# A change to a kernel

A Trainium2 kernel in raw Bass. Each change is traced through the code before it is run; then its result is given, and at the end why.

## The inputs

From the reference program:

~~~python
D_MODEL = 1024
BATCH = 1
SEQ = 1024
DEPTH = 1
DEC_BATCH = 1
DEC_SEQ = 64
PAST_LEN = 1024
CHUNK = 64
Q_BLOCK = 128
H_A = 8
DH_A = 64
H_B = 4
DH_B = 64
DV_B = 2 * DH_B
W_A = H_A * DH_A
W_B = H_B * DV_B
D_FF = 2816
CONV_W = 3
EPS = 1e-6
LAYER_IDX = 1
LAMBDA_INIT = 0.8 - 0.6 * math.exp(-0.3 * (LAYER_IDX - 1))
ALIBI_SLOPES = np.array([2.0 ** (-8.0 * (i + 1) / H_B) for i in range(H_B)], dtype=np.float32)
SPLIT_POINTS = [W_A, 2 * W_A, 3 * W_A, 3 * W_A + H_A,
                3 * W_A + H_A + W_B, 3 * W_A + H_A + 2 * W_B, 3 * W_A + H_A + 3 * W_B,
                3 * W_A + H_A + 3 * W_B + D_MODEL]
N_IN = 3 * W_A + H_A + 3 * W_B + 2 * D_MODEL
kernel_name = 'hybrid_fox_diff_convffn_stream_step'
_drawn_inputs = setup_inputs
def setup_inputs(seed: int = 0) -> dict:
    key = jax.random.key(seed)
    keys = jax.random.split(key, 28)
    def n(i, shape, scale):
        return scale * jax.random.normal(keys[i], shape, jnp.float32)
    return {
        'x_prompt': n(0, (BATCH, SEQ, D_MODEL), 1.0),
        'x_sample': n(1, (DEC_BATCH, DEC_SEQ, D_MODEL), 1.0),
        'cache_a_k': n(2, (DEC_BATCH, PAST_LEN, H_A, DH_A), 1.0),
        'cache_a_v': n(3, (DEC_BATCH, PAST_LEN, H_A, DH_A), 1.0),
        'cache_a_logf': jax.nn.log_sigmoid(2.0 + n(4, (DEC_BATCH, PAST_LEN, H_A), 1.0)),
        'cache_b_k': n(5, (DEC_BATCH, PAST_LEN, H_B, 2, DH_B), 1.0),
        'cache_b_v': n(6, (DEC_BATCH, PAST_LEN, H_B, DV_B), 1.0),
        'state_ffn_conv': n(7, (DEC_BATCH, CONV_W - 1, 2 * D_FF), 1.0),
        'g_attn': 1.0 + n(8, (D_MODEL,), 0.1),
        'w_in': n(9, (D_MODEL, N_IN), D_MODEL ** -0.5),
        'b_f': 2.0 + n(10, (H_A,), 0.5),
        'qn_a': 1.0 + n(11, (DH_A,), 0.1),
        'kn_a': 1.0 + n(12, (DH_A,), 0.1),
        'qn_b': 1.0 + n(13, (DH_B,), 0.1),
        'kn_b': 1.0 + n(14, (DH_B,), 0.1),
        'lambda_q1': n(15, (DH_B,), 0.1),
        'lambda_k1': n(16, (DH_B,), 0.1),
        'lambda_q2': n(17, (DH_B,), 0.1),
        'lambda_k2': n(18, (DH_B,), 0.1),
        'subln_b': 1.0 + n(19, (DV_B,), 0.1),
        'w_oa': n(20, (W_A, D_MODEL), W_A ** -0.5),
        'w_ob': n(21, (W_B, D_MODEL), W_B ** -0.5),
        'w_out': n(22, (D_MODEL, D_MODEL), D_MODEL ** -0.5),
        'g_ffn': 1.0 + n(23, (D_MODEL,), 0.1),
        'w_up': n(24, (D_MODEL, 2 * D_FF), D_MODEL ** -0.5),
        'conv_w': n(25, (CONV_W, 2 * D_FF), CONV_W ** -0.5),
        'conv_b': n(26, (2 * D_FF,), 0.01),
        'w_down': n(27, (D_FF, D_MODEL), D_FF ** -0.5),
    }
def setup_inputs(seed=0):
    import zlib
    import numpy as np
    out = dict(_drawn_inputs(seed))
    spreads = {}
    factors = {'cache_a_logf': 4.407, 'qn_a': 3.28, 'lambda_k2': 4.028, 'conv_b': 8.0}
    for name, (base, spread) in spreads.items():
        noise = np.random.default_rng([zlib.crc32(name.encode()), seed]).standard_normal(out[name].shape)
        drawn = base * np.exp(spread * noise) if base else spread * noise
        out[name] = __import__('jax').numpy.asarray(drawn.astype(out[name].dtype))
    for name, factor in factors.items():
        out[name] = (out[name] * factor).astype(out[name].dtype)
    return out
~~~

## The kernel

This version passes the check below. Parts that the changes do not touch are left out, as marked.

~~~python
import math
from contextlib import ExitStack
import concourse.bass as bass
from concourse import mybir
F32 = mybir.dt.float32
F32R = mybir.dt.float32r
F16 = mybir.dt.float16
BF16 = mybir.dt.bfloat16
I32 = mybir.dt.int32
ALU = mybir.AluOpType
ACT = mybir.ActivationFunctionType
AX = mybir.AxisListType.X
P = 128
D = 1024
T_P = 1024
T_S = 64
T = T_P + T_S
PAST = 1024
KB = D // P
DH = 64
H_A = 8
W_A = 512
# ... lines 23 to 29 left out
EXPONENT = 0x7F800000
ONE_EXP = 1 << 23
NT = 9
CHUNKS = [(0, 364), (364, 364), (728, 360)]
Z_QA, Z_KA, Z_VA, Z_F = 0, W_A, 2 * W_A, 3 * W_A
Z_QB = 3 * W_A + H_A
Z_KB, Z_VB = Z_QB + W_B, Z_QB + 2 * W_B
Z_G = Z_QB + 3 * W_B
UNITS = 8
# ... lines 39 to 56 stand in the diff
                 (2, 0): ["G12"], "end": ["OT0", "OT1", "OT2"]}
    at_once = {"CS0": [("CB",)]}
    then = {"CS0": [("VC",)], **({"KT2": [("H", "FIRST")], "VT2": [("ROOT",)]} if nxt else {})}
    later = {"VS0": [("VB",)], **({"V2": [("VA",)], "VT2": [("RD",)], "G02": [("SCALE",)], "KT2": [("L", "FIRST")]} if nxt else {})}
    for a, b in WEIGHTS_AFTER[nxt].items():
        then[a] = then.get(a, []) + [("H", b)]
        later[a] = later.get(a, []) + [("L", b)]
    acts, pending = [], []
# ... lines 65 to 70 stand in the diff
            pending.extend(later.get(n, []))
    def act_flush():
        plan.extend(acts)
# ... lines 74 to 137 left out
    assert not pending and not acts
    return plan
# ... lines 140 to 145 stand in the diff
        if it[0] == "J":
            job[it[1]] = len(job) + 1
# ... lines 148 to 163 left out
def build(nc, ins, outs):
# ... lines 165 to 169 left out
    w_in_v = w_in.rearrange("(k p) n -> p k n", p=P)
# ... lines 171 to 182 left out
    def alloc(stack):
        return (lambda n, s, d=F32: stack.enter_context(nc.sbuf_tensor(n, s, d)),
                lambda n, s: stack.enter_context(nc.psum_tensor(n, s, F32)))
    sb, pb = alloc(ctx)
# ... lines 187 to 191 left out
    gain_attn, gain_ffn = vecs[:, 264:272], vecs[:, 272:280]
# ... lines 193 to 213 left out
    bf_t = small[0:H_A, 36:37]
    one_t = small[:, 40:41]
    ones_b = sb("ones_b", [P, P], BF16)
    peak_b = sb("peak_b", [P, 4], BF16)
    f_scl = sb("f_scl", [P, 32])
    f_top, f_scale, f_next, f_inv = (f_scl[:, 2 * i:2 * i + 2] for i in range(4))
# ... lines 220 to 225 stand in the diff
    psT = pb("psT", [P, 2 * 512])
    psO = pb("psO", [P, 512])
    TGROUPS = [range(0, 3), range(3, 6), range(6, 9)]
    ring_u = [banks[0], banks[1], psS[:, 0:512], psS[:, 512:1024], psS[:, 1024:1536], psO]
    ring_d = [banks[0], banks[1], psO]
# ... lines 231 to 242 stand in the diff
    xT = sb1("xT", [P, KB, T])
    sq1 = [sb1(f"sq1_{i}", [P, T]) for i in range(2)]
    rstd1 = sb1("rstd1", [P, T])
# ... lines 246 to 254 left out
    sb1b, _ = alloc(s1b)
    fz = sb1b("fz", [H_A, T])
# ... lines 257 to 263 left out
    sb2, _ = alloc(s2)
# ... lines 265 to 271 left out
    zq, zk, zv = (sb2(n, [P, T]) for n in ("zq", "zk", "zv"))
# ... lines 273 to 283 left out
    gate_st = [zv, sqq]
# ... lines 285 to 288 left out
    sb3, _ = alloc(s3)
# ... lines 290 to 293 left out
    sb3r, _ = alloc(s3r)
# ... lines 295 to 297 left out
    sb3m, _ = alloc(s3m)
    ms = [sb3m(f"m_{'hl'[h]}", [P, KB, T], F32R) for h in range(2)]
    s3o = ExitStack()
    sb3o, _ = alloc(s3o)
# ... lines 302 to 306 left out
    sb4, _ = alloc(s4)
# ... lines 308 to 319 left out
    sb5, _ = alloc(s5)
# ... lines 321 to 331 left out
    s5.close()
    s3.close()
    names = ("ld_vec ld_x0 ld_x1 ld_xs ld_small ld_clog lf_out c_out x_out "
             "idt cst dst msk vecT vecD xT_f xT_e sq_d ms_f sqrt1 xh_s xl_s xh_d pool1 "
             "fz_e fchain lf_d csum_d clT_f clT_e lfT_f lfT_e lam_v lam_a small_d vpad "
             "wraw_s wh_d wl_d pj_f pj_d kcl_d s_f s_d p_d rd_d cb_d t_f th_d tl_d av_f o_d om_d "
             "rs_d of_d sq_rt rt_d norm_d sph_d spl_d vch_d vcl_d dch st_v st_k st_g0 st_g1 st_o ld_vc ld_kc ld_cum "
# ... lines 339 to 345 stand in the diff
            return
        e.wait_ge(S[name], value)
    def hold(e, name, value, own):
# ... lines 349 to 355 left out
    J_PRO, J_UNIT = len(JOBS1), len(INDEX["A", True][0])
    assert J_UNIT % 2 == 0 and J_UNIT == len(INDEX["B", True][0])
    J1 = {n: i + 1 for i, n in enumerate(JOBS1)}
    def bank_of(idx, U):
        return banks[(idx - 1 + (0 if U is None else J_PRO)) % 2]
    class Unit:
        def __init__(self, u, kind, nxt):
            self.u, self.kind, self.nxt = u, kind, nxt
            self.plan = PLANS[kind, nxt]
            self.job, self.item, self.exp, self.grp = INDEX[kind, nxt]
# ... lines 366 to 371 stand in the diff
        def turn(self, i):
            return TILES.index(i) % 2
        def buffer(self, i, m):
            return (self.grp[i, m] - 1) % 2
        def turned(self, i, m):
            b = 512 * self.buffer(i, m) if i <= 3 else 0
            return psT[:, b:1024]
        def turned_after(self, i, m):
# ... lines 380 to 385 stand in the diff
        with e.Fori(0, 3) as u:
            body(Unit(u, "A", True))
# ... lines 388 to 391 left out
    block = ctx.enter_context(nc.Block())
    @block.sync
    def _(sp):
        sp.dma_start(x_tm[0:T_S, 8, :], x_s[0]).then_inc(S["ld_xs"], 16)
        for h in range(2):
# ... lines 397 to 416 stand in the diff
            sp.wait_ge(S["rt_o"], n * 16 + 16)
            for x, dst in enumerate((sqq, sqk)):
                for h in range(2):
# ... lines 420 to 425 stand in the diff
                return w_in_v[:, :, at:at + P]
            lo = base - first * P
            view = w_in_v[:, :, lo % P:lo % P + (5128 - lo % P) // P * P].rearrange("p k (u c) -> u p k c", c=P)
            return view[u + lo // P]
        def body(U):
# ... lines 431 to 445 stand in the diff
        ob = w_ob.rearrange("(k p) (i s c) -> i s p k c", p=P, c=P, s=2)
        wo = w_out.rearrange("(k p) (i s c) -> i s p k c", p=P, c=P, s=2)
        for s in range(2):
            sp.dma_start(wraw3[s][:, 0:4, :], oa[0][s]).then_inc(S[f"w3_s{s}"], 16)
            sp.dma_start(wraw3[s][:, 4:8, :], ob[0][s]).then_inc(S[f"w3_s{s}"], 16)
# ... lines 451 to 459 left out
        base, f0 = 8, 0
# ... lines 461 to 597 left out
        for name, value in (("lf_out", 32), ("st_v", 32 * 8), ("st_k", 32 * 8), ("edge_o", 32),
                            ("y_o0", 128), ("y_o1", 128)):
            pool.wait_ge(S[name], value)
    @block.tensor
    def _(pe):
        def mm(out, w, x, first, last, **kw):
            return pe.matmul(out, w, x, start=first, stop=last, **kw)
        def split_product(out, ws, xs, kblocks, tok, lo=0, hi=None):
            steps = [(k, ab) for k in kblocks for ab in PASSES]
# ... lines 607 to 612 left out
        def square_sums(k):
            pe.wait_ge(S["sq_d"], k + 1)
            if k == 0:
                pe.wait_ge(S["cst"], 1)
# ... lines 617 to 622 stand in the diff
            for part, (t0, t1, out) in enumerate(((0, 4, psT[:, 0:512]), (4, 8, psT[:, 512:1024]), (8, 9, psO[:, 0:T_S]))):
                wait(pe, "xT_e", 3 * (k - 1) + part + 1)
# ... lines 625 to 640 left out
        pe.wait_ge(S["ld_clog"], 16)
# ... lines 642 to 647 stand in the diff
            c0, m = CHUNKS[c]
            return split_product(bank[:, 0:m], wsp[slot], xn, range(KB), slice(c0, c0 + m), lo, hi)
        def transposed(bank, src, tiles, tail_rows=T_S):
# ... lines 651 to 654 left out
        def job(name, n, idx, base_of, U=None, lo=0, hi=None):
            bank = bank_of(idx, U)
            if lo == 0:
                wait(pe, "pj_d", n - 2)
                for x in range(2):
                    if idx - 2 == (J1 if U is None else U.job).get(f"KC{x}"):
                        pe.wait_ge(S["kcl_d"], (0 if U is None else U.u * 2 + 2) + x + 1)
# ... lines 662 to 668 stand in the diff
                if hi is not None:
                    return
            elif kind in ("SQ", "SK"):
                pe.wait_ge(S["pj_d"], base_of(f"{kind[1]}{c}"))
# ... lines 673 to 700 left out
            r.then_inc(S["pj_f"], 1)
        for it in PROLOGUE_PLAN:
            if isinstance(it, str):
                if it == "F0":
# ... lines 705 to 710 stand in the diff
                            r = proj(first6[n], 1, slot, n % 3, 3 * k, 3 * k + 3)
                            if k == KB - 1:
                                r.then_inc(S["pj_f"], 1)
                elif J1[it] > 6:
                    job(it, J1[it], J1[it], lambda name: J1[name])
                if it == "V0":
                    pe.wait_ge(S["lf_d"], 1)
                    for t in range(NT):
# ... lines 719 to 728 stand in the diff
                    job(it[1], U.j0 + idx, idx, lambda name: U.j0 + U.job[name], U, lo, hi)
                    begun = it[1] if it[0] == "HALF" else None
                elif it[0] == "S":
# ... lines 732 to 742 left out
                    src, at, q0 = (ks, k0, P * i) if i < 8 else (kcs, k0, T - P) if k0 < PAST else (ks, T_P, T - P)
# ... lines 744 to 755 left out
                elif it[0] == "T":
# ... lines 757 to 764 left out
                    src, out = sc[U.turn(i)][m], U.turned(i, m)
                    if i == 8:
                        pe.sem_inc(S["hold_pe"], 1)
                        for kb in range(8):
                            pe.transpose(psT[:, DH * kb:DH * kb + DH], src[DH:P, P * kb:P * kb + P], ident[DH:P, DH:P])
                        r = pe.transpose(psT[0:T_S, 512:512 + DH], src[DH:P, T_P:T], ident[DH:P, DH:P])
                    else:
# ... lines 772 to 780 stand in the diff
                    if U.grp[i, m] > 1:
                        pe.wait_ge(S["o_d"], g - 1)
# ... lines 783 to 791 left out
                    for tb, (src, kb, nk) in enumerate(parts):
                        last = tb == len(parts) - 1
                        q = slice(wq * tb, wq * tb + wq)
# ... lines 795 to 800 stand in the diff
            for k in range(4):
# ... lines 802 to 805 left out
        def merge(i):
            for s in range(2):
# ... lines 808 to 813 left out
                for c, (c0, m) in enumerate(CHUNKS):
# ... lines 815 to 818 left out
                    tok = slice(c0, c0 + m)
# ... lines 820 to 928 left out
    def _(act):
        def copy(out, in_, **kw):
            return act.activation(out, in_, ACT.Copy, **kw)
        act.wait_ge(S["idt"], 2)
# ... lines 933 to 957 stand in the diff
            if k == 3:
                act.wait_ge(S["clT_f"], 1)
                copy(clog[:], psT[0:H_A, 0:PAST]).then_inc(S["clT_e"], 1)
        def evacuate(name, n, idx, base_of, U=None):
            bank = first6[idx - 1] if U is None and idx <= 6 else bank_of(idx, U)
            kind, c = name[:-1], int(name[-1])
# ... lines 964 to 975 stand in the diff
                    if U is None:
                        act.wait_ge(S["x_out"], 16 * KB)
                        act.wait_ge(S["xl_s"], KB)
                    else:
                        act.wait_ge(S["spl_d"], U.u * 3 + 3)
                        if kind == "Q":
# ... lines 982 to 993 stand in the diff
            elif kind in ("VT", "KT"):
                dst = v_tm if kind == "VT" else k_tm
                if c == 0 and U is not None:
# ... lines 997 to 1010 left out
            elif kind == "KC":
                if U is not None:
                    act.wait_ge(S["s_f"], U.s0 + U.item[8, 2, 1])
                r = copy(kcs[0][:, 512 * c:512 * c + 512], bank[:])
            elif kind in ("G0", "G1"):
                g = int(kind[1])
                if c == 0 and not U.nxt:
# ... lines 1018 to 1024 stand in the diff
                    act.wait_ge(S["iv_d"], U.u + 1)
                by, by_8 = (o_inv, c_inv) if U.kind == "A" else (sub_inv[:, 0:1], sub_inv[:, 1:2])
                whole = (3 if c < 2 else 2) * P
                dst = oT_st if U.nxt else o_all[:, UNITS - 1, :]
# ... lines 1029 to 1032 left out
        def norm_roots(U=None):
            act.wait_ge(S["ms_i"], 16 if U is None else U.u * 16 + 32)
            act.activation(root[:], meansq[:], ACT.Sqrt, bias=eps_t).then_inc(S["sq_rt"], 1)
        def split_qkv(U=None, parts=(0, 1, 2)):
# ... lines 1037 to 1058 left out
        for it in PROLOGUE_PLAN:
# ... lines 1060 to 1065 left out
            elif it[0] == "FORGET":
                act.wait_ge(S["lam_v"], 3)
                act.activation(lamt[:, 130:132], lamt[:, 128:130], ACT.Exp).then_inc(S["lam_a"], 1)
                act.wait_ge(S["pj_d"], J1["F2"])
                act.activation(fa[:], fz[:], ACT.Abs).then_inc(S["fz_e"], 1)
                act.wait_ge(S["fz_e"], 1)
                act.activation(fa[:], fa[:], ACT.Exp, scale=-1.0).then_inc(S["fz_e"], 1)
# ... lines 1073 to 1082 stand in the diff
                split_qkv(parts=it[1:])
        def body(U):
            u = U.u
            for it in U.plan:
# ... lines 1087 to 1112 left out
                elif it[0] == "SQO":
# ... lines 1114 to 1118 left out
                    else:
                        act.wait_ge(S["om_d"], g - 1 + (u * 9 - 36))
                    act.activation(junk[:], o_tm[:, i, :], ACT.Square, scale=c_inv if i == 8 else o_inv,
                                   accum_out=sumsq[:, i:i + 1]).then_inc(S["om_d"], 1)
                elif it[0] == "H":
# ... lines 1124 to 1130 stand in the diff
                    split_qkv(U, it[1:])
                    if 2 in it[1:] and U.kind == "A" and U.next_kind == "B":
                        act.wait_ge(S["dst"], 1)
                        act.activation(dist, dist_i, ACT.Abs).then_inc(S["dst_a"], 1)
# ... lines 1135 to 1142 left out
        last = J_PRO + 7 * J_UNIT
# ... lines 1144 to 1199 left out
        act.sem_inc(S["yT_free"], 3)
# ... lines 1201 to 1203 left out
        for gi, ng in enumerate(GROUPS):
# ... lines 1205 to 1241 left out
            def down(i):
                for s in range(2):
# ... lines 1244 to 1251 left out
                    if final:
                        wait(act, f"y_o{s}", i * 32)
                        for part in range(3):
                            act.wait_ge(S["yT_f"], i * 6 + (3 * s + part + 1))
                            bank = (psT[:, 0:512], psT[:, 512:1024], psS[:, 0:512])[part]
# ... lines 1257 to 1273 left out
    def _(dve):
# ... lines 1275 to 1281 left out
        def rest(out, in_, high):
            return dve.tensor_tensor(out, in_, high_of(high), ALU.subtract)
# ... lines 1284 to 1299 stand in the diff
        dve.tensor_scalar(sub_g, sub_g, 1.0 - LAMBDA_INIT, None, ALU.mult).then_inc(S["small_d"], 1)
        dve.tensor_tensor(lamt[:, 0:DH], lamv[:, 0, :], lamv[:, 1, :], ALU.mult).then_inc(S["lam_v"], 1)
        dve.tensor_tensor(lamt[:, DH:2 * DH], lamv[:, 2, :], lamv[:, 3, :], ALU.mult).then_inc(S["lam_v"], 1)
        dve.wait_ge(S["lam_v"], 2)
        dve.tensor_reduce(out=lamt[:, 128:130], in_=lamt[:, 0:128].rearrange("p (a d) -> p a d", a=2),
# ... lines 1305 to 1317 stand in the diff
        for k in range(1, KB):
            if k >= 2:
# ... lines 1320 to 1325 stand in the diff
            dve.reciprocal(root[:], root[:]).then_inc(S["rt_d"], 1)
        def normalize(U=None):
            kind = "A" if U is None else U.next_kind
            dve.wait_ge(S["rt_i"], 64 if U is None else U.u * 64 + 128)
# ... lines 1330 to 1332 left out
        def split_qkv(U=None, parts=(0, 1, 2)):
# ... lines 1334 to 1341 left out
        def scale_of(found, scale, inverse, n0, p_inverse):
            top = scl[:, 1:2]
# ... lines 1344 to 1352 left out
        def peak_of_v(U=None):
# ... lines 1354 to 1356 left out
        def scale_v(U=None):
# ... lines 1358 to 1364 left out
        for it in PROLOGUE_PLAN:
# ... lines 1366 to 1368 left out
            elif it[0] == "FORGET":
# ... lines 1370 to 1386 left out
                dve.tensor_tensor_scan(csum[:, 0, 0:T_P], fones[:, 0:T_P], logf[:, 0:T_P], 0.0,
                                       ALU.mult, ALU.add).then_inc(S["csum_d"], 1)
                dve.tensor_tensor_scan(csum[:, 1, 0:PAST], fones[:, 0:PAST], clog[:], 0.0,
                                       ALU.mult, ALU.add).then_inc(S["csum_d"], 1)
                dve.wait_ge(S["csum_d"], 2)
# ... lines 1392 to 1405 stand in the diff
                normalize()
            elif it[0] == "SPLIT":
                split_qkv(parts=it[1:])
        def body(U):
# ... lines 1410 to 1412 left out
            for it in U.plan:
                if it[0] == "J" and it[1][:2] == "KC":
                    idx = U.job[it[1]]
                    cached_k_low(U.j0 + idx, bank_of(idx, U), int(it[1][2]))
                elif it[0] == "GS":
# ... lines 1418 to 1423 stand in the diff
                    dve.tensor_scalar(dist, dist, 0.25, None, ALU.mult).then_inc(S["dch"], 1)
                    n_link += 1
                    dve.wait_ge(S["dch"], links + n_link)
                elif it[0] == "CA":
                    dve.wait_ge(S["ld_vc"], u * 16 + 16)
                    dve.tensor_reduce(out=scl[:, 4:5], in_=vc_raw.rearrange("p t c -> p (t c)"), axis=AX, op=ALU.max,
                                      apply_absolute_value=True)
                    dve.tensor_reduce(out=scl[:, 5:6], in_=v_tm[:, 8, :], axis=AX, op=ALU.max,
                                      apply_absolute_value=True).then_inc(S["cm_d"], 1)
                    dve.wait_ge(S["cm_d"], u + 1)
                    dve.tensor_tensor(c_peak, scl[:, 4:5], scl[:, 5:6], ALU.max).then_inc(S["ca_d"], 1)
                elif it[0] == "CB":
                    dve.wait_ge(S["pj_d"], U.j0 + U.job["CS0"])
                    scale_of("cb2_d", c_scale, c_inv, u * 8 + 4, p_inv_b if U.kind == "B" else 1.0 / P_SCALE)
                elif it[0] == "VC":
# ... lines 1439 to 1444 stand in the diff
                    scale_v(U)
# ... lines 1446 to 1491 left out
                elif it[0] == "AV":
# ... lines 1493 to 1495 left out
                    if U.grp[i, m] == 1 and (not isinstance(u, int) or u > 0):
                        dve.wait_ge(S["pj_f"], U.j0)
                    w = DH if U.kind == "A" else P
                    rows_o = slice(DH, P) if i == 8 else slice(0, P)
                    dve.tensor_reduce(out=o_tm[rows_o, i, w * m:w * m + w],
# ... lines 1501 to 1507 stand in the diff
                    normalize(U)
                elif it[0] == "SPLIT":
# ... lines 1510 to 1581 left out
        def up_scale(s, found, steps, bank):
            power_scale(found, steps, f_top[:, s:s + 1], f_scale[:, s:s + 1], f_next[:, s:s + 1], bank[:, s:s + 1], "fs_d")
        def up_low(s):
            scaled_rest(w_f[s][1], wraw3[s][:], f_scale[:, s:s + 1], w_f[s][0]).then_inc(S["w3l"], 1)
# ... lines 1586 to 1592 stand in the diff
            for c, (c0, m) in enumerate(CHUNKS):
# ... lines 1594 to 1600 left out
                r = dve.tensor_reduce(out=x_peaks[:, j:j + 1], in_=x1[:, fb, c0:c0 + m], axis=AX, op=ALU.max,
                                      apply_absolute_value=True)
# ... lines 1603 to 1608 left out
            else:
                if fb == KB - 1:
# ... lines 1611 to 1616 left out
                    dve.tensor_reduce(out=peak_b[:, 2:3], in_=x_peaks[:], axis=AX, op=ALU.max,
                                      apply_absolute_value=True).then_inc(S["fp_d"], 1)
                    power_scale(3, 0, x_top, x_scale, x_inv, psS[:, 2:3], "xs_d")
                    dve.wait_ge(S["xs_d"], 3)
                    dve.tensor_scalar(x_gain, gain_ffn, x_scale, None, ALU.mult).then_inc(S["xs_d"], 1)
# ... lines 1622 to 1749 left out
def kernel(**inputs):
# ... lines 1751 to 1756 left out
    for name in _INS:
        a = _np.ascontiguousarray(inputs[name])
        arrays[f"in_{name}"] = a
        ins.append(nc.dram_tensor(f"in_{name}", a.shape, _mybir.dt.from_np(a.dtype), kind="ExternalInput").ap())
    for i, shape in enumerate(_OUTS):
        outs.append(nc.dram_tensor(f"out_{i}", shape, _mybir.dt.float32, kind="ExternalOutput").ap())
# ... lines 1763 to 1765 left out
~~~

## The check

Each version is built for the chip and then run in the instruction-level simulator with its race detector on. The run must end, and the outputs must be finite and agree with the reference within bounds. A version can fail by a data race, a semaphore race, a deadlock, NaN or inf, wrong values, a read of memory that it has not written, or a refusal by the build. The simulator fills memory that was never written with NaN and refuses most reads of bytes that still belong to an earlier tile.

## Change 1, to the kernel above

~~~diff
--- before.py
+++ after.py
@@ -39,18 +39,22 @@
 TILES = [7, 6, 5, 8, 4, 3, 2, 1, 0]
 GROUPS = [6, 6, 5, 5]
 PASSES = [(0, 0), (0, 1), (1, 0)]
-PROLOGUE_PLAN = ["F0", "F1", "F2", ("W", "K"), "Q0", "Q1", "Q2", ("FORGET",), ("W", "V"), "K0", "K1", "K2",
+PROLOGUE_PLAN = ["F0", "F1", "F2", ("W", "K"), "Q0", "Q1", "Q2", ("W", "V"), ("FORGET",), "K0", "K1", "K2",
                  "SQ0", "SQ1", "SQ2", "SK0", "SK1", "SK2", "KC0", "KC1", "V0", "V1", ("NORM",), "V2", ("VA",), "VT0", "VT1",
-                 "VT2", "VS0", ("VB",), ("SCALE",), "KT0", "KT1", "KT2", ("SPLIT", 0, 1),
-                 ("WFIRST",), ("SPLIT", 2)]
+                 "VT2", "VS0", ("VB",), ("SCALE",), ("WA", 0), ("WA", 1), "KT0", "KT1", "KT2", ("WP", 3), ("WS", 3),
+                 ("SPLIT", 0, 1), ("WFIRST",), ("SPLIT", 2)]
 PROLOGUE_JOBS = [x for x in PROLOGUE_PLAN if isinstance(x, str)]
-PROLOGUE_BLOCKS = {"F": (1, 1), "Q": (2, 0), "K": (3, 1), "V": (4, 0)}
+PROLOGUE_BLOCKS = {"F": (1, 1, 1), "Q": (2, 0, 0), "K": (3, 1, 2), "V": (4, 0, 3), "FIRST": (5, 0, 0)}
+BATCHES = {"late": (0, 2), "early": (2, 5)}
 def unit_plan(kind, nxt):
     if nxt:
-        slots = {"first": ["Q0"], "second": ["Q1"], "third": ["Q2"], (0, 0): ["V0"], (0, 1): ["SQ0"], (1, 0): ["V1"],
-                 (1, 1): ["CS0", "SQ1"], (2, 0): ["V2"], (2, 1): ["SQ2"], (3, 0): ["K0"], (3, 1): ["K1", "SK0"],
-                 (4, 0): ["K2", "SK1"], (4, 1): ["SK2", "VT0"], (5, 0): ["VT1", "VT2"], (5, 1): ["G00"], (6, 0): ["VS0"],
-                 (6, 1): ["G01"], (7, 0): ["G02"], (7, 1): ["KC0"], (8, 0): ["G10", "KC1", "KT0", "KT1", "KT2"], (8, 1): ["G11"],
+        slots = {"first": [("WA", 2), "Q0"], "second": [("WA", 3), "Q1"], "third": [("WA", 4), "Q2"],
+                 (0, 0): ["V0", ("WP", 0), ("WS", 0)], (0, 1): ["SQ0"], (1, 0): ["V1"],
+                 (1, 1): ["CS0", "SQ1"], (2, 0): ["V2"], (2, 1): ["SQ2"],
+                 (3, 0): ["K0"], (3, 1): ["K1", "SK0"], (4, 0): ["K2", "SK1"],
+                 (4, 1): ["SK2", "VT0"], (5, 0): ["VT1", "VT2"], (5, 1): ["G00"], (6, 0): ["VS0"],
+                 (6, 1): ["G01"], (7, 0): ["G02"], (7, 1): ["KC0", ("WA", 0)],
+                 (8, 0): [("WA", 1), "G10", ("WP", 1), ("WS", 1), "KC1", "KT0", "KT1", "KT2"], (8, 1): ["G11"],
                  "end": [ "G12", "OT0", "OT1", "OT2"]}
     else:
         slots = {"first": ["G00"], "second": ["G01"], "third": ["G02"], (0, 0): ["G10"], (1, 0): ["G11"], (1, 1): ["CS0"],
@@ -65,6 +69,9 @@
     plan = [("GS",)]
     def jobs(slot):
         for n in slots.get(slot, []):
+            if isinstance(n, tuple):
+                plan.append(n)
+                continue
             plan.append(("J", n))
             plan.extend(at_once.get(n, []))
             acts.extend(then.get(n, []))
@@ -140,6 +147,8 @@
 WEIGHTS_AFTER = {True: {"Q0": "V", "V1": "K", "K2": "G0", "G01": "G1"}, False: {"G00": "G1"}}
 BLOCKS = {True: ["Q", "V", "K", "G0", "G1"], False: ["G0", "G1"]}
 SLOT = {"FIRST": 0, "Q": 0, "V": 1, "K": 0, "G0": 0, "G1": 1}
+HOME = {"FIRST": 0, "Q": 0, "V": 1, "K": 2, "G0": 3, "G1": 4}
+LAST_HOME = {"G0": 0, "G1": 1}
 def plan_index(plan):
     job, item, exp, grp = {}, {}, {}, {}
     for it in plan:
@@ -220,6 +229,11 @@
     x_top, x_scale, x_inv = (f_scl[:, 8 + i:9 + i] for i in range(3))
     x_gain = f_scl[:, 16:24]
     x_peaks = sb("x_peaks", [P, 3 * KB])
+    w_scl = sb("w_scl", [P, 40])
+    w_top, w_scale, w_inv, w_more = (w_scl[:, 6 * i:6 * i + 6] for i in range(4))
+    gain_in = w_scl[:, 24:32]
+    last_inv = w_scl[:, 32:34]
+    peak_w = sb("peak_w", [P, 8], BF16)
     xact = ExitStack()
     banks = [pb(f"bank{i}", [P, 512]) for i in range(2)]
     psS = pb("psS", [P, 3 * 512])
@@ -231,12 +245,14 @@
     first6 = [banks[0], banks[1], psS[:, 0:512], psS[:, 512:1024], psS[:, 1024:1536], psO]
     three = [psS[:, 512 * c:512 * c + CHUNKS[c][1]] for c in range(3)]
     sb_n, _ = alloc(xact)
-    xn = [sb_n("xn_hi", [P, KB, T], F32R), sb_n("xn_lo", [P, KB, T], F32R)]
-    wraw = sb_n("wraw", [P, KB, P])
-    wsp = [[sb_n(f"w_{'hl'[h]}{s}", [P, KB, P], F32R) for h in range(2)] for s in range(2)]
+    xn = [sb_n("xn_hi", [P, KB, T], F16), sb_n("xn_lo", [P, KB, T], F16)]
+    wraw_0 = sb_n("wraw_0", [P, KB, P])
+    wsp = [[sb_n(f"w_{'hl'[h]}{s}", [P, KB, P], F16) for h in range(2)] for s in range(2)]
     ident_r = sb_n("ident_r", [P, P], F32R)
     mask_r = sb_n("mask_r", [P, P], F32R)
     half_ones = sb_n("half_ones", [P, P])
+    wraw = [wraw_0[:]] + [sb_n(f"wraw_{i}", [P, KB, P])[:] for i in range(1, 5)]
+    sb_n("room", [P, KB * T - 2 * KB * P])
     s1 = ExitStack()
     sb1, _ = alloc(s1)
     x_tm = sb1("x_tm", [P, NT, D])
@@ -339,7 +355,7 @@
              "w3_s0 w3_s1 w3h w3l ld_o oh_d ol_d mg_f mg_d ld_g gmul m_h m_l ld_xi0 ld_xi1 wo_f x1_d sq4_d sq4h sq4l "
              "ms4_f sqrt4 x2h x2l on4 ones_d up_f up_free u_free edge_d edge_o edgeT_f edgeT_e ct_a c1_d silu_d gm_d gh_d gl_free dn_f dn_free "
              "hold_pe cm_d ssq_d va_d vb_d ca_d cb2_d scd iv_d spb_d "
-             "fp_d fp_f fs_d fi_d xp_d xs_d onb dst_a dst_m idr ms_o ms_i rt_o rt_i state_d yT_f yT_free y_o0 y_o1 pads hold_dve hold_pool dchain").split()
+             "wa_d wp_f ws_d gp_d gp_f gs_d gh2_d fp_d fp_f fs_d fi_d xp_d xs_d onb dst_a dst_m idr ms_o ms_i rt_o rt_i state_d yT_f yT_free y_o0 y_o1 pads hold_dve hold_pool dchain").split()
     S = {n: sem(n) for n in names}
     def wait(e, name, value):
         if isinstance(value, int) and value <= 0:
@@ -366,6 +382,7 @@
             self.next_kind = None if not nxt else ("B" if kind == "B" or (isinstance(u, int) and u == 3) else "A")
             self.j0 = u * J_UNIT + J_PRO
             self.w0 = u * 5 + 4
+            self.home = HOME if nxt else LAST_HOME
             self.s0 = u * ITEMS
             self.p0 = u * 18
             self.g0 = u * 18 if kind == "A" else u * 9 + 36
@@ -380,6 +397,10 @@
             g = self.grp[i, m]
             before = {n: t for t, n in self.grp.items()}.get(g - 1)
             return 2 if i <= 3 and before[0] <= 3 else 1
+        def batch(self, late):
+            return self.u * 2 + (4 + late)
+        def scaled(self, name):
+            return self.batch(1 if name == "FIRST" else 0 if self.nxt and name != "V" else -1)
         def block(self, name):
             return self.w0 + (6 if name == "FIRST" else BLOCKS[self.nxt].index(name) + 1)
     def units(e, body):
@@ -397,20 +418,17 @@
             half = slice(D // 2 * h, D // 2 * (h + 1))
             sp.dma_start(x_tm[:, 0:8, half], x_p.rearrange("o (t p) d -> (o p) t d", p=P)[:, :, half]
                          ).then_inc(S[f"ld_x{h}"], 16)
-        def load_w(dst, b, src):
-            wait(sp, "wl_d", b - 1)
-            sp.dma_start(dst, src).then_inc(S["wraw_s"], 16)
-        for n, c in enumerate([Z_F, Z_QA, Z_KA, Z_VA]):
-            load_w(wraw[:], n + 1, w_in_v[:, :, c:c + P])
-        def spread_roots(count, n, meanwhile=None):
+        def load_w(home, src):
+            sp.dma_start(wraw[home], src).then_inc(S["wraw_s"], 16)
+        for name, c in (("F", Z_F), ("Q", Z_QA), ("K", Z_KA), ("V", Z_VA)):
+            load_w(PROLOGUE_BLOCKS[name][2], w_in_v[:, :, c:c + P])
+        def spread_roots(count, n):
             sp.wait_ge(S["pj_d"], count)
             sp.dma_start(ms_scr[0:2], sqq[0:2, :]).then_inc(S["ms_o"], 16)
             sp.dma_start(ms_scr[2:4], sqk[0:2, :]).then_inc(S["ms_o"], 16)
             sp.wait_ge(S["ms_o"], n * 32 + 32)
             sp.dma_start(meansq[:], ms_scr.rearrange("r t -> (r t)").rearrange("(p c) -> p c", p=P)
                          ).then_inc(S["ms_i"], 16)
-            if meanwhile:
-                load_w(*meanwhile)
             sp.wait_ge(S["rt_d"], n + 1)
             sp.dma_start(rt_scr.rearrange("r t -> (r t)").rearrange("(p c) -> p c", p=P), root[:]
                          ).then_inc(S["rt_o"], 16)
@@ -420,6 +438,7 @@
                     sp.dma_start(dst[DH * h:DH * h + DH, :], rt_scr[2 * x + h:2 * x + h + 1].broadcast_to([DH, T])
                                  ).then_inc(S["rt_i"], 16)
         spread_roots(J1["SK2"], 0)
+        sp.wait_ge(S["wl_d"], 4)
         def cols(base, first, u):
             if isinstance(u, int):
                 at = base + (u - first) * P
@@ -431,15 +450,15 @@
             if U.nxt:
                 to_b = U.next_kind == "B"
                 for name, base in zip("QVK", (Z_QB, Z_VB, Z_KB) if to_b else (Z_QA, Z_VA, Z_KA)):
-                    load_w(wraw[:], U.block(name),
-                           cols(base, 4 if to_b else 0, U.u + 1))
+                    if name != "Q":
+                        sp.wait_ge(S["wl_d"], U.block(name) - 5)
+                    load_w(U.home[name], cols(base, 4 if to_b else 0, U.u + 1))
             gv = w_in_v[:, :, Z_G:].rearrange("p k (u g c) -> u g p k c", g=2, c=P)
-            load_w(wraw[:], U.block("G0"), gv[U.u][0])
-            last = (wraw[:], U.block("G1"), gv[U.u][1])
+            for g, name in enumerate(("G0", "G1")):
+                sp.wait_ge(S["wl_d"], U.block(name) - 5)
+                load_w(U.home[name], gv[U.u][g])
             if U.nxt:
-                spread_roots(U.j0 + U.job["SK2"], U.u + 1, last)
-            else:
-                load_w(*last)
+                spread_roots(U.j0 + U.job["SK2"], U.u + 1)
         units(sp, body)
         wait(sp, "pj_f", J_PRO + 7 * J_UNIT + INDEX["B", False][0]["G12"])
         oa = w_oa.rearrange("(k p) (i s c) -> i s p k c", p=P, c=P, s=2)
@@ -617,6 +636,9 @@
             for c, (c0, n) in enumerate(CHUNKS):
                 r = mm(three[c], all_ones[:], sq1[k % 2][:, c0:c0 + n], k == 0, k == KB - 1)
             r.then_inc(S["ms_f"], 1)
+        def spread_weights(out, found, lo, hi):
+            pe.wait_ge(S["wa_d"], found)
+            mm(out[:, 0:hi - lo], ones_b[:], peak_w[:, lo:hi], True, True).then_inc(S["wp_f"], 1)
         for k in range(KB):
             if k % (KB // 2) == 0:
                 pe.wait_ge(S[f"ld_x{k // (KB // 2)}"], 16)
@@ -642,6 +664,10 @@
         for t in range(8):
             r = pe.transpose(psT[0:H_A, P * t:P * t + P], clog_tm[:, t, :], ident[:])
         r.then_inc(S["clT_f"], 1)
+        pe.wait_ge(S["onb"], 1)
+        pe.wait_ge(S["gp_d"], 1)
+        mm(banks[1][:, 0:1], ones_b[:], peak_w[:, 5:6], True, True).then_inc(S["gp_f"], 1)
+        spread_weights(banks[0][:], 2, 0, 2)
         def proj(bank, block_no, slot, c, lo, hi):
             if c == 0 and lo == 0:
                 pe.wait_ge(S["wl_d"], block_no)
@@ -662,7 +688,7 @@
             kind, c = name[:-1], int(name[-1])
             if kind in ("F", "Q", "K", "V", "G0", "G1"):
                 if U is None:
-                    no, slot = PROLOGUE_BLOCKS[kind]
+                    no, slot, _ = PROLOGUE_BLOCKS[kind]
                 else:
                     no, slot = U.block(kind), SLOT[kind]
                 r = proj(bank, no, slot, c, lo, hi)
@@ -705,6 +731,9 @@
                     pe.wait_ge(S["wl_d"], 2)
                     pe.wait_ge(S["vecD"], 1)
                     for k in range(KB):
+                        if k == 5:
+                            pe.wait_ge(S["clT_e"], 1)
+                            spread_weights(psT, 4, 2, 4)
                         pe.wait_ge(S["xl_s"], k + 1)
                         for n in range(6):
                             slot = PROLOGUE_BLOCKS["FQ"[n // 3]][1]
@@ -719,10 +748,17 @@
                         n = T_S if t == 8 else P
                         r = pe.transpose(psO[0:n, 8 * t:8 * t + 8], logf[:, P * t:P * t + n], ident[0:H_A, 0:H_A])
                     r.then_inc(S["lfT_f"], 1)
+            elif it[0] == "WP":
+                pe.wait_ge(S["ws_d"], 5)
+                spread_weights(psT, 6, *BATCHES["late"])
         def body(U):
             u = U.u
             begun = None
+            last_av, spread = None, None
             for it in U.plan:
+                if it[0] == "AV" and spread:
+                    pe.wait_ge(S["ws_d"], U.batch(spread[0]) * 4 - 3)
+                    spread = None
                 if it[0] in ("HALF", "J"):
                     idx = U.job[it[1]]
                     lo, hi = (12 if it[1] == begun else 0), (12 if it[0] == "HALF" else None)
@@ -772,9 +808,16 @@
                         for kb in range(i + 1):
                             r = pe.transpose(out[:, P * kb:P * kb + P], src[:, P * kb:P * kb + P], ident[:])
                     r.then_inc(S["t_f"], 1)
+                elif it[0] == "WP":
+                    if last_av is None:
+                        pe.wait_ge(S["spl_d"], u * 3 + 3)
+                    else:
+                        pe.wait_ge(S["o_d"], last_av)
+                    spread_weights(psO[:, 300:308], u * 5 + (9, 11)[it[1]], *BATCHES[("early", "late")[it[1]]])
+                    spread = it[1:]
                 elif it[0] == "AV":
                     i, m = it[1:]
-                    g = U.g0 + U.grp[i, m]
+                    last_av = g = U.g0 + U.grp[i, m]
                     if U.grp[i, m] == 1:
                         pe.wait_ge(S["spl_d"], u * 3 + 3)
                     pe.wait_ge(S["tl_d"], g)
@@ -795,6 +838,7 @@
                         mm(psO[rows_o, 0:2 * w], high[0:nk, q], src[0:nk, kb, :, vc], tb == 0, False)
                         r = mm(psO[rows_o, 0:w], low[0:nk, q], src[0:nk, kb, 0, vc], False, last)
                     r.then_inc(S["av_f"], 1)
+        pe.wait_ge(S["ws_d"], 9)
         units(pe, body)
         def branch(s, x, tok, g, begin=False):
             out = (psS, psT)[g][:, 512 * x:512 * x + tok.stop - tok.start]
@@ -933,25 +977,23 @@
         copy(ident_r[:], ident[:]).then_inc(S["idr"], 1)
         act.wait_ge(S["msk"], 2)
         copy(mask_r[:], maskf[:]).then_inc(S["idr"], 1)
-        def w_high(slot, number, sem_name=None, value=None):
-            act.wait_ge(S["wraw_s"], number * 16)
+        def w_high(slot, home, batch, sem_name=None, value=None):
             if sem_name:
                 act.wait_ge(S[sem_name], value)
-            copy(wsp[slot][0][:], wraw[:]).then_inc(S["wh_d"], 1)
+            act.wait_ge(S["ws_d"], batch * 4 - 1)
+            copy(wsp[slot][0][:], wraw[home], scale=w_scale[:, home:home + 1]).then_inc(S["wh_d"], 1)
         for k in range(KB):
             for part, (a, b, src) in enumerate(((0, 512, psT[:, 0:512]), (512, 1024, psT[:, 512:1024]), (1024, T, psO[:, 0:T_S]))):
                 act.wait_ge(S["xT_f"], 3 * k + part + 1)
                 copy(xT[:, k, a:b], src).then_inc(S["xT_e"], 1)
-            if k == 3:
-                w_high(1, 1)
-            elif k == 7:
-                w_high(0, 2)
         act.wait_ge(S["vecT"], 1)
         copy(vecs[:, 0:280], psO[:, 0:280]).then_inc(S["vecD"], 1)
         act.wait_ge(S["ms_f"], KB)
         act.wait_ge(S["cst"], 2)
         for c, (c0, n) in enumerate(CHUNKS):
             act.activation(rstd1[:, c0:c0 + n], three[c], ACT.Sqrt, bias=eps_t).then_inc(S["sqrt1"], 1)
+        for name in ("F", "Q"):
+            w_high(*PROLOGUE_BLOCKS[name][1:], 1)
         for k in range(KB):
             act.wait_ge(S["xh_d"], k + 1)
             copy(xn[0][:, k, :], sq1[k % 2][:]).then_inc(S["xh_s"], 1)
@@ -964,12 +1006,15 @@
             u = 0 if U is None else U.u + 1
             act.wait_ge(S["pj_f"], n)
             if kind in ("F", "Q", "K", "V", "G0", "G1"):
+                home = PROLOGUE_BLOCKS[kind][2] if U is None else U.home[kind]
+                inverse = w_inv[:, home:home + 1]
+            if kind in ("F", "Q", "K", "V", "G0", "G1"):
                 c0, m = CHUNKS[c]
                 src, tok = bank[:, 0:m], slice(c0, c0 + m)
             if kind == "F":
                 if c == 0:
                     act.wait_ge(S["small_d"], 1)
-                r = act.activation(fz[:, tok], bank[0:H_A, 0:m], ACT.Identity, bias=bf_t)
+                r = act.activation(fz[:, tok], bank[0:H_A, 0:m], ACT.Identity, bias=bf_t, scale=inverse[0:H_A, :])
             elif kind in ("Q", "K"):
                 z, q = (zq, sqq) if kind == "Q" else (zk, sqk)
                 if c == 0:
@@ -982,12 +1027,12 @@
                             wait(act, "st_g1", U.u * 16)
                         else:
                             act.wait_ge(S["vcl_d"], U.u + 1)
-                copy(z[:, tok], src)
-                r = act.activation(q[:, tok], src, ACT.Square)
+                copy(z[:, tok], src, scale=inverse)
+                r = act.activation(q[:, tok], src, ACT.Square, scale=inverse)
             elif kind == "V":
                 if c == 0 and U is not None:
                     wait(act, "st_g0", U.u * 16)
-                r = copy(zv[:, tok], src)
+                r = copy(zv[:, tok], src, scale=inverse)
             elif kind in ("SQ", "SK"):
                 c0, m = CHUNKS[c]
                 r = copy((sqq if kind == "SQ" else sqk)[0:2, c0:c0 + m], bank[0:2, 0:m])
@@ -1018,7 +1063,11 @@
                     act.wait_ge(S[f"st_g{g}"], U.u * 16)
                 if c == 0 and U.nxt:
                     act.wait_ge(S["norm_d"] if g == 1 else S["va_d"], U.u + 2)
-                r = act.activation(gate_st[g][:, tok], src, ACT.Tanh, scale=0.5)
+                if c == 0 and g == 0 and not U.nxt:
+                    act.wait_ge(S["gh2_d"], 1)
+                if not U.nxt:
+                    inverse = last_inv[:, g:g + 1]
+                r = act.activation(gate_st[g][:, tok], src, ACT.Tanh, scale=inverse)
             elif kind == "OT":
                 if c == 0:
                     act.wait_ge(S["vcl_d"], U.u + 1)
@@ -1073,10 +1122,9 @@
                 act.wait_ge(S["fz_e"], 2)
                 act.activation(fa[:], fa[:], ACT.Ln, bias=one_t[0:H_A]).then_inc(S["fz_e"], 1)
             elif it[0] == "W" and it[1] in ("K", "V"):
-                no, slot = PROLOGUE_BLOCKS[it[1]]
-                w_high(slot, no, "pj_f", J1["F2" if it[1] == "K" else "Q2"])
+                w_high(*PROLOGUE_BLOCKS[it[1]][1:], 2, "pj_f", J1["F2" if it[1] == "K" else "Q2"])
             elif it[0] == "WFIRST":
-                w_high(0, 5, "pj_f", J1["V2"])
+                w_high(*PROLOGUE_BLOCKS["FIRST"][1:], 3, "pj_f", J1["V2"])
             elif it[0] == "NORM":
                 norm_roots()
             elif it[0] == "SPLIT":
@@ -1124,7 +1172,7 @@
                     name = it[1]
                     before = {"V": U.j0, "K": U.j0 + U.job.get("Q2", 0), "G0": U.j0 + U.job.get("K2", 0),
                               "G1": U.j0 + U.job.get("V2", 0), "FIRST": U.j0 + U.job["G02"]}[name]
-                    w_high(SLOT[name], U.block(name), "pj_f", before)
+                    w_high(SLOT[name], HOME[name] if U.nxt else LAST_HOME[name], U.scaled(name), "pj_f", before)
                 elif it[0] == "ROOT":
                     norm_roots(U)
                 elif it[0] == "SPLIT":
@@ -1284,16 +1332,45 @@
         def scaled_rest(out, in_, scale, high):
             return dve.scalar_tensor_tensor(out, in_, scale, high, ALU.mult, ALU.subtract)
         dve.memset(one_t, 1.0)
-        def w_low(slot, number):
+        dve.memset(ones_b[:], 1.0).then_inc(S["onb"], 1)
+        def w_low(slot, home, number):
             dve.wait_ge(S["wh_d"], number)
-            rest(wsp[slot][1][:], wraw[:], wsp[slot][0][:]).then_inc(S["wl_d"], 1)
+            scaled_rest(wsp[slot][1][:], wraw[home], w_scale[:, home:home + 1], wsp[slot][0][:]).then_inc(S["wl_d"], 1)
+        def w_peak(home, number):
+            dve.wait_ge(S["wraw_s"], number * 16)
+            dve.tensor_reduce(out=peak_w[:, home:home + 1], in_=wraw[home].rearrange("p k c -> p (k c)"), axis=AX,
+                              op=ALU.max, apply_absolute_value=True).then_inc(S["wa_d"], 1)
+        def power_of(top, scale, inverse, found, steps, before, headroom):
+            dve.tensor_scalar(top, found, 2.0 ** -100, None, ALU.max).then_inc(S[steps], 1)
+            dve.wait_ge(S[steps], before + 1)
+            dve.tensor_scalar(top.bitcast(I32), top.bitcast(I32), EXPONENT, None, ALU.bitwise_and).then_inc(S[steps], 1)
+            dve.wait_ge(S[steps], before + 2)
+            dve.tensor_scalar(inverse.bitcast(I32), top.bitcast(I32), float(-headroom * ONE_EXP), None, ALU.add)
+            dve.tensor_scalar(scale.bitcast(I32), top.bitcast(I32), -1.0, float((254 + headroom) * ONE_EXP),
+                              ALU.mult, ALU.add).then_inc(S[steps], 1)
+            dve.wait_ge(S[steps], before + 3)
+        def w_power(number, found, batch, more):
+            lo, hi = batch
+            dve.wait_ge(S["wp_f"], number)
+            power_of(w_top[:, lo:hi], w_scale[:, lo:hi], w_inv[:, lo:hi], found[:, 0:hi - lo], "ws_d", number * 4 - 4, 14)
+            dve.tensor_tensor(w_inv[:, lo:hi], w_inv[:, lo:hi], more, ALU.mult).then_inc(S["ws_d"], 1)
         for k in range(KB):
             dve.wait_ge(S["xT_e"], 3 * k + 3)
             wait(dve, "ms_f", k - 1)
             dve.tensor_tensor(sq1[k % 2][:], xT[:, k, :], xT[:, k, :], ALU.mult).then_inc(S["sq_d"], 1)
-            if k == 4:
-                w_low(1, 1)
-        w_low(0, 2)
+            if k >= 4:
+                name = "FQKV"[k - 4]
+                w_peak(PROLOGUE_BLOCKS[name][2], PROLOGUE_BLOCKS[name][0])
+        dve.wait_ge(S["vecD"], 1)
+        dve.tensor_reduce(out=peak_w[:, 5:6], in_=gain_attn, axis=AX, op=ALU.max,
+                          apply_absolute_value=True).then_inc(S["gp_d"], 1)
+        dve.wait_ge(S["gp_f"], 1)
+        power_of(w_top[:, 5:6], w_scale[:, 5:6], w_inv[:, 5:6], banks[1][:, 0:1], "gs_d", 0, 9)
+        dve.tensor_scalar(gain_in, gain_attn, w_scale[:, 5:6], None, ALU.mult)
+        dve.tensor_copy(w_more[:, 0:4], w_inv[:, 5:6].broadcast_to([P, 4]))
+        dve.tensor_copy(w_more[:, 4:5], w_inv[:, 5:6]).then_inc(S["gs_d"], 1)
+        dve.wait_ge(S["gs_d"], 4)
+        w_power(1, banks[0], BATCHES["late"], w_more[:, 0:2])
         dve.wait_ge(S["ld_small"], 16 * 14)
         dve.tensor_scalar(gq_a, gq_a, -DH ** -0.5, None, ALU.mult)
         dve.tensor_scalar(gq_b, gq_b, -DH ** -0.5, None, ALU.mult)
@@ -1305,13 +1382,15 @@
                           axis=AX, op=ALU.add).then_inc(S["lam_v"], 1)
         dve.wait_ge(S["sqrt1"], 3)
         link(dve.reciprocal(rstd1[:], rstd1[:]))
+        for name in "FQ":
+            w_low(*PROLOGUE_BLOCKS[name][1:], PROLOGUE_BLOCKS[name][0])
         def x_scaled(k):
             wait(dve, "xh_s", k - 1)
-            dve.scalar_tensor_tensor(sq1[k % 2][:], xT[:, k, :], gain_attn[:, k:k + 1], rstd1[:],
+            dve.scalar_tensor_tensor(sq1[k % 2][:], xT[:, k, :], gain_in[:, k:k + 1], rstd1[:],
                                      ALU.mult, ALU.mult).then_inc(S["xh_d"], 1)
         def x_low(k):
             dve.wait_ge(S["xh_s"], k + 1)
-            rest(xn[1][:, k, :], sq1[k % 2][:], xn[0][:, k, :]).then_inc(S["xl_s"], 1)
+            scaled_rest(xn[1][:, k, :], sq1[k % 2][:], 1.0, xn[0][:, k, :]).then_inc(S["xl_s"], 1)
         dve.wait_ge(S["ms_f"], KB)
         dve.wait_ge(S["vecD"], 1)
         x_scaled(0)
@@ -1320,6 +1399,9 @@
                 dve.wait_ge(S["xl_s"], k - 1)
             x_scaled(k)
             x_low(k - 1)
+            if k == 6:
+                w_power(2, psT, (2, 4), w_more[:, 0:2])
+                dve.tensor_scalar(w_more[:, 3:5], w_more[:, 3:5], 0.5, None, ALU.mult).then_inc(S["gs_d"], 1)
         x_low(KB - 1)
         def invert_roots(U=None):
             dve.wait_ge(S["sq_rt"], 1 if U is None else U.u + 2)
@@ -1392,14 +1474,17 @@
                 dve.tensor_tensor_scan(csum[:, 1, PAST:T], fones[:, PAST:T], logf[:, T_P:T],
                                        csum[:, 1, PAST - 1:PAST], ALU.mult, ALU.add).then_inc(S["csum_d"], 1)
             elif it[0] == "W" and it[1] in ("K", "V"):
-                no, slot = PROLOGUE_BLOCKS[it[1]]
-                w_low(slot, no)
+                w_low(*PROLOGUE_BLOCKS[it[1]][1:], PROLOGUE_BLOCKS[it[1]][0])
+            elif it[0] == "WA":
+                w_peak(it[1], it[1] + 5)
+            elif it[0] == "WS":
+                w_power(3, psT, BATCHES["late"], w_more[:, 0:2])
             elif it[0] == "VA":
                 peak_of_v()
             elif it[0] == "VB":
                 scale_v()
             elif it[0] == "WFIRST":
-                w_low(0, 5)
+                w_low(0, 0, 5)
             elif it[0] == "NORM":
                 invert_roots()
             elif it[0] == "SCALE":
@@ -1418,6 +1503,8 @@
                     dve.wait_ge(S["pj_d"], U.j0)
                     dve.wait_ge(S["vb_d"], u + 1)
                     dve.tensor_copy(o_inv, v_inv).then_inc(S["iv_d"], 1)
+                    if not U.nxt:
+                        dve.tensor_scalar(last_inv, w_inv[:, 0:2], 0.5, None, ALU.mult).then_inc(S["gh2_d"], 1)
                     if U.kind == "A":
                         continue
                     dve.wait_ge(S["dst_m"], 1)
@@ -1439,6 +1526,11 @@
                     dve.wait_ge(S["vch_d"], u + 1)
                     scaled_rest(vc_hl[:, :, 1, :], vc_raw, c_scale, vc_hl[:, :, 0, :])
                     scaled_rest(v_hl[:, 8, 1, :], v_tm[:, 8, :], c_scale, v_hl[:, 8, 0, :]).then_inc(S["vcl_d"], 1)
+                elif it[0] == "WA":
+                    w_peak(it[1], u * 5 + (5 + it[1] if it[1] >= 2 else 10 + it[1]))
+                elif it[0] == "WS":
+                    lo, hi = BATCHES[("early", "late")[it[1]]]
+                    w_power(U.batch(it[1]), psO[:, 300:308], (lo, hi), w_more[:, lo:hi])
                 elif it[0] == "VA":
                     peak_of_v(U)
                 elif it[0] == "VB":
@@ -1501,7 +1593,7 @@
                                       in_=psO[rows_o, 0:2 * w].rearrange("p (a d) -> p d a", a=2),
                                       axis=AX, op=ALU.add).then_inc(S["o_d"], 1)
                 elif it[0] == "L":
-                    w_low(SLOT[it[1]], U.block(it[1]))
+                    w_low(SLOT[it[1]], HOME[it[1]] if U.nxt else LAST_HOME[it[1]], U.block(it[1]))
                 elif it[0] == "RD":
                     invert_roots(U)
                 elif it[0] == "SCALE":
@@ -1586,7 +1678,6 @@
         def take_inverse(steps):
             dve.wait_ge(S["fs_d"], steps)
             dve.tensor_scalar(f_inv, f_next, x_inv, None, ALU.mult).then_inc(S["fi_d"], 1)
-        dve.memset(ones_b[:], 1.0).then_inc(S["onb"], 1)
         for fb in range(KB):
             if fb >= 6:
                 peak(fb - 6, 128 + 16 * 5)
~~~

### Trace

1. Hunks in order.
- Plans: `FORGET` moves behind `("W","V")`. `WA`, `WP`, `WS` entries are added, with `PROLOGUE_BLOCKS` triples, `BATCHES`, `HOME` and `LAST_HOME`.
- Buffers: adds `w_scl` and `peak_w`. `xn` and `wsp` become F16, five `wraw` homes appear, and `room` is added.
- Semaphores: `wa_d wp_f ws_d gp_d gp_f gs_d gh2_d`.
- Unit: `home`, `batch`, `scaled`.
- SP: `load_w` loses its wait. The homes are loaded on `wraw_s`, with `wl_d` waits in the units.
- PE: `spread_weights` into `banks[0]`, `psT` and `psO[:, 300:308]`; the gain sum goes into `banks[1]`.
- ACT: `w_high` scales after `ws_d`; evacuations use `w_inv` or `last_inv`.
- DVE: `w_peak`, `power_of`, `w_power`, `gain_in`, `w_more`, `last_inv`; the `ones_b` memset moves earlier.

2. Space, bytes per partition. `xn` falls by 2·8·1088·2 = 34816 and `wsp` by 4·1024·2 = 8192. The four new homes add 16384 and `room` adds (8704−2048)·4 = 26624. The net inside `xact` is zero. Outside it, `w_scl` adds 160 and `peak_w` 16. That growth is small.

3. Scale arithmetic. `top` is at least 2^-100 and is reduced to its exponent. `inverse` is top·2^-14, and `scale` has exponent field 268 − e. The constant 268·2^23 exceeds int32 alone, but it is an fp32 intermediate. With a sum near 13, e = 130 and the result is 138·2^23, exact and in range. The largest scaled weight is below 2^15, under the F16 limit. Gain headroom 9 gives a scale near 4 for a sum near 150. Two F16 halves still hold about 22 bits. Numerically sound.

4. Prologue PSUM. Could `spread_weights(banks[0][:], 2, 0, 2)` meet job F0 in the same bank? F0 waits `wl_d` >= 2. Both `w_low` calls follow `w_power(1, banks[0], ...)` on DVE, so the read is over. The gain sum sits in another bank. At k == 5, PE waits `clT_e` before writing `psT`; ACT raises it at k == 3, and DVE reaches `w_power(2, psT, ...)` at k == 6. No cycle: PE needs only `xl_s` 5 before that point. The late `WP` waits `ws_d` >= 5, the first step of batch 2, after which `psT` has been read. Units start after `ws_d` >= 9, the same point of batch 3.

5. Unit counts. `wa_d` is 6 after the prologue; three early peaks make 9 and two late ones 11, matching `(9, 11)` for u = 0. Batch numbers for u = 0 are 4 and 5; for u = 3, 10 and 11. `scaled("V")` is u·2+3, the previous late batch. `FIRST` takes u·2+5. For unit 7, G0 is block 40 and G1 block 41; unit 6's peaks wait for numbers 40 and 41, homes 0 and 1. The numbering agrees.

6. Is psO safe? `WP` waits `spl_d` u·3+3, or `o_d` at `last_av`. The next `AV` waits `ws_d` at batch·4−3, after DVE's read of columns 300 onward. Within the plan DVE handles the earlier AV before the `WS`, so PE and DVE do not wait on each other. Whether an AV follows the last WP depends on an omitted part of the plan.

7. Home reuse. Unit 0 V goes to home 1, K to home 2, G0 to home 3; `sp.wait_ge(S["wl_d"], 4)` covers all prologue readers. Middle trip u = 3: Q is block 20 in home 0, whose former block 15 was consumed before SK2 of unit 2, and `spread_roots` waits for that job. V is block 21 and waits for `wl_d` 16. Last trip: block 40 waits for 35, block 41 for 36. No load overwrites a home still being read.

8. Do the scalars survive? `w_inv[:, 2:5]` is rewritten at slot (0,0), after DVE's `pj_d` >= `U.j0` in `GS`, so the previous G12 evacuation is finished. `w_more` is halved in columns 3:5 after `gs_d` 4, while prologue V explicitly uses columns 0:2. In the last unit `last_inv` is guarded by `gh2_d`. `w_inv` step 4 precedes the matching `w_low` on DVE, and PE's `wl_d` wait carries it to ACT. These close.

9. Now `wraw_s`. Previously `load_w` had `wait(sp, "wl_d", b - 1)`, so load b was issued only after load b−1 had landed and been consumed. Now only `sp.dma_start(wraw[home], src).then_inc(S["wraw_s"], 16)` remains, called for F, Q, K and V with nothing between. DVE's first peak executes `dve.wait_ge(S["wraw_s"], number * 16)` with number = 1: it asks for 16 while up to four DMAs, worth 64, are in flight. Number 2 asks for 32, number 3 for 48. Only number 4 is a full total.

10. Can the queue order close this? The Trainium skill's DMA page states that completion is not FIFO per issuing engine. It also says that two in-flight DMAs sharing one semaphore can satisfy a wait before the earlier one has landed. Each DMA posts up to 16 separate increments, so F's value 16 can be made from parts of F and Q. `w_peak` would then read `wraw[1]` while F is still landing there. No other wait of DVE names the F load: `xT_e` and `ms_f` concern x only.

11. Does a later wait restore order? In unit 0 SP issues Q, V, K, G0, G1 (blocks 5 to 9); their waits need at most `wl_d` 4, already met. DVE waits 80 for home 0 and 96 for home 1 with up to five loads outstanding. The same hazard returns in other units. The neighbouring code keeps separate names for concurrent loads (`ld_x0`/`ld_x1`, `w3_s0`/`w3_s1`), and the printed DMA waits on shared names ask for full totals, such as `ld_small` at 16·14. The new pattern stands apart.

12. Weighing. Space, batch numbers, PSUM reuse and home reuse close. The open fault is the intermediate wait on `wraw_s`, first met at F's peak. It is structural on every schedule, although its data effect depends on timing. The forecast is a semaphore race, where different DMAs' increments can meet one wait. The remaining doubt is whether the detector treats one SP queue as completing in order; if it does, nothing else found would fail.

Verdict before the run: it fails with a semaphore race (chance of passing: 36 in 100).

### Result

The version failed with a semaphore race.

~~~text
SemaphoreRace: DVE (I-11107) waits for semaphore $136 wraw_s >= 16, which can be met by SP (I-55) (incremented it to 16) and also by SP (I-58) (incremented it to 64): on hardware the wait may pass after either.
~~~

## Trying a fix

Steps 9 and 10 found it: DVE's first peak waits for `wraw_s` >= 16, which SP I-55 can meet and SP I-58, bringing the total to 64, can meet too. Each load must follow its predecessor's full landing; making `load_w` wait covers units as well, without spending more semaphores.

~~~diff
--- before.py
+++ after.py
@@ -419,8 +419,9 @@
             sp.dma_start(x_tm[:, 0:8, half], x_p.rearrange("o (t p) d -> (o p) t d", p=P)[:, :, half]
                          ).then_inc(S[f"ld_x{h}"], 16)
-        def load_w(home, src):
+        def load_w(home, number, src):
+            wait(sp, "wraw_s", number * 16 - 16)
             sp.dma_start(wraw[home], src).then_inc(S["wraw_s"], 16)
         for name, c in (("F", Z_F), ("Q", Z_QA), ("K", Z_KA), ("V", Z_VA)):
-            load_w(PROLOGUE_BLOCKS[name][2], w_in_v[:, :, c:c + P])
+            load_w(PROLOGUE_BLOCKS[name][2], PROLOGUE_BLOCKS[name][0], w_in_v[:, :, c:c + P])
         def spread_roots(count, n):
             sp.wait_ge(S["pj_d"], count)
@@ -453,9 +454,9 @@
                     if name != "Q":
                         sp.wait_ge(S["wl_d"], U.block(name) - 5)
-                    load_w(U.home[name], cols(base, 4 if to_b else 0, U.u + 1))
+                    load_w(U.home[name], U.block(name), cols(base, 4 if to_b else 0, U.u + 1))
             gv = w_in_v[:, :, Z_G:].rearrange("p k (u g c) -> u g p k c", g=2, c=P)
             for g, name in enumerate(("G0", "G1")):
                 sp.wait_ge(S["wl_d"], U.block(name) - 5)
-                load_w(U.home[name], gv[U.u][g])
+                load_w(U.home[name], U.block(name), gv[U.u][g])
             if U.nxt:
                 spread_roots(U.j0 + U.job["SK2"], U.u + 1)
~~~

Load n is now issued only after `wraw_s` holds 16·(n−1), so its increments follow every one that an earlier peak counted, and each DVE wait has one meaning. SP waits only for its own loads, so no cycle arises; blocks 1 to 41 run without a gap. Space and semaphore count stay unchanged. The remaining risk is a second fault behind the first, in the `psO` sums or in a left-out part of the plan. Chance of passing: 80 in 100.

The patched version passed the check.

The pass confirms that the added order satisfies the detector, in the simulator and not on a chip; no hunk was tested alone. It cures the fault but adds more order than needed: loads into different homes no longer overlap, although the five homes and the loading ahead of use remain. "Each load must follow its predecessor's full landing" is too strong: a semaphore per load in flight would also do.

## Why change 1 failed

A wait for a count names a particular load only if every increment outside that count is ordered after the wait, or after the increments that it counted. On a chip, the Trainium skill's DMA page says, loads in flight can finish out of issue order, and their partial increments can fill each other's count.

Before the change, `wait(sp, "wl_d", b - 1)` protected these lines: each load was issued only after its predecessor had landed and been split.

A chip could be harmed: the peak may read `wraw[1]` before F has landed, so the scale may come from wrong bytes. ACT's `w_high` no longer waits for the load itself but for `ws_d`; for F that step follows the V peak's wait for the full 64, so F's bytes have landed by then and only the peak is at risk. The chip effect is not run.

The trace in hindsight. The forecast was right, and steps 9 and 10 decided it. The result settles step 12's doubt whether the detector takes one SP queue as completing in order: it does not. Step 11's later waits, 80 and 96, are not in the message but follow the same pattern, and the patched version orders those loads by the same line of `load_w`. Step 6 left one order to an omitted part of the plan. The patched version's pass named no second fault in the simulator, but it does not test the conclusions of steps 2 to 8 one by one, and its loads run under more order than step 7 assumed.

To carry over. When a change turns one staging buffer into several and drops the wait between their DMA loads, check every wait on the shared semaphore: a value below the total in flight names no particular load, so each load in flight needs its own semaphore, the wait has to ask for the full total, or each load has to be issued after the earlier waits or after the increments that they count.
